# A change to a kernel

A Trainium2 kernel in raw Bass. Each change is traced through the code before it is run; then its result is given, and at the end why.

## The inputs

From the reference program:

~~~python
D_MODEL = 1024
BATCH = 1
SEQ = 512
DEPTH = 2
A_HEAD_DIM = 64
A_Q_HEADS = 8
A_KV_HEADS = 2
WINDOW = 128
ROPE_THETA = 10000.0
B_HEADS = 4
B_HEAD_DIM = 128
B_CONV = 4
B_CHUNK = 64
LRU_WIDTH = D_MODEL
LRU_BLOCKS = 4
LRU_CONV = 4
LRU_C = 8.0
D_FF = 4 * D_MODEL
A_Q_W = A_Q_HEADS * A_HEAD_DIM
A_KV_W = A_KV_HEADS * A_HEAD_DIM
B_W = B_HEADS * B_HEAD_DIM
HYB_SPLITS = (A_Q_W, A_KV_W, A_KV_W, 3 * B_W, B_W, B_HEADS, B_HEADS)
HYB_PROJ = A_Q_W + 2 * A_KV_W + 4 * B_W + 2 * B_HEADS
MIX_W = A_Q_W + B_W
N_HYB = (DEPTH + 1) // 2
N_REC = DEPTH // 2
DN_ALPHA = (2 * DEPTH) ** 0.25
DN_BETA = (8 * DEPTH) ** -0.25
LN_EPS = 1e-5
NORM_EPS = 1e-6
HEAD_DIM = 64
A_GROUPS = ((128, 1), (512, 4), (2048, 16))
A_HEADS_PER_GROUP = 4
A_HEADS = A_HEADS_PER_GROUP * len(A_GROUPS)
A_WIDTH = A_HEADS * HEAD_DIM
B_HEADS_2 = D_MODEL // HEAD_DIM
B_WIDTH = B_HEADS_2 * HEAD_DIM
N_A = DEPTH // 2
N_B = DEPTH - N_A
D_FF_2 = 2816
CONV_W = 3
ROPE_DIM = HEAD_DIM // 4
BLK = 128
def setup_inputs(seed=0):
    out = dict(first_inputs(seed))
    for name, value in second_inputs(seed + 1).items():
        if name != "x":
            out[name + "_2"] = value
    return out
def setup_inputs(seed=0):
    import zlib
    import numpy as np
    out = dict(_drawn_inputs(seed))
    spreads = {}
    factors = {'hyb_sinks': 26.336,
     'hyb_a_log': 3.104,
     'hyb_norm_w': 23.337,
     'rec_b_a': 51.386,
     'rec_b_x': 8.0,
     'conv_b_2': 4.932}
    for name, (base, spread) in spreads.items():
        noise = np.random.default_rng([zlib.crc32(name.encode()), seed]).standard_normal(out[name].shape)
        drawn = base * np.exp(spread * noise) if base else spread * noise
        out[name] = __import__('jax').numpy.asarray(drawn.astype(out[name].dtype))
    for name, factor in factors.items():
        out[name] = (out[name] * factor).astype(out[name].dtype)
    return out
~~~

## The kernel

This version passes the check below. Parts that the changes do not touch are left out, as marked.

~~~python
import numpy as np
import concourse.bass as bass
from concourse import mybir
from contextlib import ExitStack
from itertools import chain
F = mybir.dt.float32
R = mybir.dt.float32r
B16 = mybir.dt.bfloat16
ACT = mybir.ActivationFunctionType
ALU = mybir.AluOpType
AXX = mybir.AxisListType.X
T = 512
# ... lines 13 to 20 left out
VEC_AT = {}
_n = 0
for _name, _k in VEC_SIZES:
# ... lines 24 to 30 stand in the diff
    at, out = 0, {}
    for name, k in parts:
        out[name] = (at, k)
# ... lines 34 to 40 left out
def plan_units():
    plan = [("hyb", i, 8) for i in range(23)] + [("hwo", i, 8) for i in range(8)]
    def mlp(l):
        out = []
        for what, q in MLP_PARTS:
# ... lines 46 to 49 left out
        for what, q in FFN_PARTS:
# ... lines 51 to 70 left out
    def at(self, key, by=1):
        self.n += by
        self.value[key] = self.n
        return self.sem, by
    def at_all(self, keys):
        self.n += len(keys)
        for key in keys:
            self.value[key] = self.n
        return self.sem, len(keys)
class Lane:
    def __init__(self, e):
        self.e, self.met = e, {}
    def wait_ge(self, signal, key):
        if self.e is COUNT:
            return
        value = signal.value[key]
        if self.met.get(signal, 0) < value:
            self.met[signal] = value
            self.e.wait_ge(signal.sem, value)
class Count:
    def then_inc(self, sem, by):
        return self
    def op(self, *args, **kw):
# ... lines 94 to 100 stand in the diff
        def sb(name, shape, dt=F):
            return ctx.enter_context(nc.sbuf_tensor(name, shape, dt))
        signals = []
        def signal(name):
            signals.append(Signal(ctx.enter_context(nc.semaphore("s_" + name))))
# ... lines 106 to 115 left out
        TM = sb("TM", [128, 8, T])
# ... lines 117 to 119 left out
        CST = sb("CST", [128, len(SMALL) * 128])
        COL = sb("COL", [128, 256])
        identb = sb("IDB", [128, 128], B16)[:, :]
        causal = sb("CSL", [128, 128], B16)[:, :]
        VEC = sb("VEC", [128, NVEC])
        PS = [ctx.enter_context(nc.psum_tensor(f"ps{i}", [128, T], F)) for i in range(8)]
        cst = {n: CST[:, 128 * i:128 * i + 128] for i, n in enumerate(SMALL)}
        ident, ones, onesd = cst["ident"], cst["ones"], cst["onesd"]
        EPS5, EPS6 = COL[:, 254:255], COL[:, 255:256]
        S1, S2, RS = TM[:, 0, :], TM[:, 1, :], TM[:, 2, :]
# ... lines 130 to 134 left out
        def vec(name, i=0, n=1, lo=0, hi=128):
            a = VEC_AT[name] + i
            return VEC[lo:hi, a:a + n]
        def c_of(base, at, name, lo=0, hi=128):
            a, k = at[name]
            return base[lo:hi, a:a + k]
        def c0(name, lo=0, hi=128):
            return c_of(Yf, at0, name, lo, hi)
        def c2(name, lo=0, hi=128):
            return c_of(ARf[:, 18 * T:], at2, name, lo, hi)
# ... lines 145 to 155 left out
        for u, (name, at, kb) in enumerate(PLAN):
            UNIT.setdefault(name, []).append(u)
# ... lines 158 to 177 left out
        def split_for(split, lane, us, i, beside=0):
# ... lines 179 to 181 left out
        def split_last(split, lane, us, m, beside, last=True):
# ... lines 183 to 186 left out
        def claim(pe, b):
            for taken, key in pe.until.pop(b, []):
                pe.wait_ge(taken, key)
# ... lines 190 to 195 left out
        def unit(pe, u, b, xh, xl, ready, fill=None):
# ... lines 197 to 219 left out
        def unit_tok(pe, us, banks, ready, strided, fill=None):
            n = len(us)
            slots, w = sorted(u % NW for u in us), 128 * n
            slots = slice(slots[0], slots[-1] + 1, max(slots[-1] - slots[0], 1))
            for b in banks:
                claim(pe, b)
            for u in us:
                pe.wait_ge(w_lo, u)
            for t in range(4):
                c = w * (t % (4 // n))
                out = PS[banks[t * n // 4]][:, c:c + w]
                for k in range(8):
                    tk = slice(t, T, 4) if strided else slice(128 * t, 128 * t + 128)
                    wh = WH[:, slots, 128 * k:128 * k + 128]
                    wl = WL[:, slots, 128 * k:128 * k + 128]
                    pe.wait_ge(*ready[k])
                    pe.e.matmul(out, XH[:, k, tk], wh, start=k == 0, stop=False)
                    pe.e.matmul(out, XL[:, k, tk], wh, start=False, stop=False)
                    mm = pe.e.matmul(out, XH[:, k, tk], wl, start=False, stop=k == 7)
                    if t == 3 and k == 7:
                        mm.then_inc(*unit_done.at_all(us))
                    if fill and k % 2:
                        fill(4 * t + k // 2)
# ... lines 243 to 252 left out
        gate_act, gate_dve, gate_pool = signal("gate_act"), signal("gate_dve"), signal("gate_pool")
        cv_act, cv_dve = signal("cv_act"), signal("cv_dve")
        rp_in, rp_rot, rp_sin, rp_cos, rp_out = [signal("rp_" + n) for n in ("in", "rot", "sin", "cos", "out")]
# ... lines 256 to 262 left out
        def tables(act):
            act.e.preload_act_table_set("natural_log_exp_and_others")
# ... lines 265 to 300 left out
        def stat_act(act, n, m, v, y, ready):
# ... lines 302 to 310 left out
            act.e.activation(TM[:, 6 + m % 2, c], y[:, c], ACT.Square).then_inc(*st_sq.at((n, m, v)))
        def stat_dve(dve, n, m, v, y, mean):
# ... lines 313 to 315 left out
            if m:
# ... lines 317 to 319 left out
                dve.e.tensor_tensor(S2[:, c], S2[:, c], TM[:, 6 + m % 2, c], ALU.add).then_inc(*st_s2.at((n, m, v)))
# ... lines 321 to 336 left out
        def mean_pe(pe, n, v):
# ... lines 338 to 340 left out
            pe.e.matmul(PS[b][:, h], onesd, S1[:, h], start=True, stop=True).then_inc(*st_sum.at((n, v, 1)))
            pe.until[b] = [(ln_c, (n, 7, v))]
        def stats_pe(pe, n, v, mean):
# ... lines 344 to 346 left out
            pe.e.matmul(PS[b][:, h], onesd, S2[:, h], start=True, stop=True).then_inc(*st_sum.at((n, v, 2)))
# ... lines 348 to 385 left out
        def center_dve(dve, n, i, v):
# ... lines 387 to 390 left out
            dve.e.tensor_tensor(TM[:, 3 + i % 3, h], X[:, i, h], PS[b][:, h], ALU.subtract).then_inc(*ln_c.at((n, i, v)))
# ... lines 392 to 431 left out
        def squares_act(act, key):
            for m in range(8):
# ... lines 434 to 437 left out
                act.e.activation(TM[:, 6 + m % 2, :] if m else S1, X[:, m, :], ACT.Square).then_inc(*rs_sq.at((key, m)))
        def squares_dve(dve, key):
            for m in range(1, 8):
# ... lines 441 to 443 left out
                dve.e.tensor_tensor(S1, S1, TM[:, 6 + m % 2, :], ALU.add).then_inc(*rs_sum.at((key, m)))
        def squares_pe(pe, key):
            claim(pe, 4)
            pe.wait_ge(rs_sum, (key, 7))
            pe.e.matmul(PS[4][:, :], onesd, S1, start=True, stop=True).then_inc(*sq_sum.at(key))
# ... lines 449 to 470 left out
        def rms_add_pool(pool, n):
            for v in range(2):
                h = HALF[v]
                for i in ON_POOL[n]:
                    pool.wait_ge(ln_c, (n, "y", i, v))
                    pool.e.tensor_tensor(X[:, i, h], X[:, i, h], TM[:, 3 + i % 3, h], ALU.add).then_inc(*ln_p.at((n, "add", i, v)))
# ... lines 477 to 575 left out
        def start_sp(sp):
            xin = D["x"].rearrange("(k p) t -> p k t", p=128)
            for m in range(8):
                sp.e.dma_start(X[:, m:m + 1, :], xin[:, m:m + 1, :]).then_inc(*x_in[m].at(0, 16))
                if m == 0:
                    sp.e.dma_start(RAW[:, 0, 0:512], D["hyb"][0, :, 0:512]).then_inc(*raw_first.at(0, 16))
                    sp.e.dma_start(RAW[:, 0, 512:1024], D["hyb"][0, :, 512:1024]).then_inc(*raw[0].at(0, 16))
# ... lines 583 to 586 left out
        def start_pool(pool):
            pool.wait_ge(x_in[1], 0)
            pool.e.dma_start(VEC[:, :], D["vec"]).then_inc(*c_vec.at(0, 16))
            pool.e.dma_start(CST[:, :], D["small"]).then_inc(*c_cst.at(0, 16))
            pool.wait_ge(x_in[7], 0)
            pool.e.dma_start(Yf[:, 0:n0], D["c0"]).then_inc(*c_c0.at(0, 16))
        def start_act(act):
            for m in range(8):
                act.wait_ge(x_in[m], 0)
                act.e.activation(XH[:, m, :], X[:, m, :], ACT.Copy).then_inc(*x_hi.at(("hyb", m)))
# ... lines 597 to 606 left out
            act.e.activation(causal, cst["causal"], ACT.Copy).then_inc(*const_b.at(0))
        def start_dve(dve):
            dve.e.memset(EPS5, 1e-5)
            dve.e.memset(EPS6, 1e-6).then_inc(*eps_set.at(0))
            for m in range(8):
                dve.wait_ge(x_hi, ("hyb", m))
                dve.e.tensor_tensor(XL[:, m, :], X[:, m, :], f32(XH[:, m, :]), ALU.subtract).then_inc(*x_lo.at(("hyb", m)))
# ... lines 614 to 621 left out
        def conv_act(act, key, dst, ps, w, taps, first, u):
            act.wait_ge(unit_done, u)
            act.e.activation(dst, ps, ACT.Identity, bias=first, scale=w(taps - 1)).then_inc(*cv_act.at(key))
        def conv_dve(dve, key, dst, ps, w, taps):
            dve.wait_ge(cv_act, key)
            for j in range(taps - 2, -1, -1):
# ... lines 628 to 630 left out
                dve.e.scalar_tensor_tensor(dst[:, s:T], ps[:, 0:T - s], w(j), dst[:, s:T],
                                           ALU.mult, ALU.add).then_inc(*cv_dve.at((key, j)))
        def softplus_act(act, own, out, x, tmp, ready):
            u, w, l, d = tmp
# ... lines 635 to 646 left out
        def softplus_dve(dve, own, out, x, tmp):
            u, w, l, d = tmp
# ... lines 649 to 670 left out
            dve.wait_ge(gate_dve, (own, "l/d"))
            dve.e.tensor_tensor(l, l, u, ALU.mult).then_inc(*gate_dve.at((own, "log1p")))
            yield
# ... lines 674 to 696 stand in the diff
        OUT_BANKS = {"hwo": (4, 5, 6, 7), "rwo": (0, 1, 2, 4), "woa": (4, 5, 6, 7), "wob": (2, 4, 5, 7)}
        def mixed(key):
            return lambda m, v: (x_mix, (key, *earlier(m, v)))
# ... lines 700 to 722 left out
        def mix_out_act(act, name, n, first=True):
            if first:
                tables(act)
# ... lines 726 to 749 left out
        def mlp_act(act, l):
            w1, w2 = UNIT[f"w1_{l}"], UNIT[f"w2_{l}"]
            for what, q in MLP_PARTS:
                o = 16 * (q % 2)
                for m in range(8):
                    if what == "up":
                        u, p = w1[8 * q + m], 8 * q + m - 2
                        split_for(split_hi, act, w1, 8 * q + m, 3)
                        r, h = TM[:, 2 + m % 2, :], TM[:, 4 + m % 2, :]
# ... lines 759 to 883 left out
        def ffn_dve(dve, l, n, take):
            up = UNIT[f"up_{l}"]
            def taps(q, m, s):
                _, blk, pair = ffn_at(q, m, s)
                dst, u = pair[s], TM[:, 6 + s, :]
# ... lines 889 to 903 left out
            for what, q in FFN_PARTS:
                if what == "up":
                    for m in range(PARTS[q]):
                        for s in range(2):
# ... lines 908 to 916 left out
                            dve.e.tensor_tensor(TM[:, 6 + s, :], PS[b][:, :], RS, ALU.mult).then_inc(*f_u.at((l, q, m, s)))
# ... lines 918 to 1023 left out
        QKV, Z, QA = [sl(i) for i in range(12)], [sl(12 + i) for i in range(4)], [sl(16 + i) for i in range(4)]
        KA, VA, GR, BR = sl(20), sl(21), sl(22), sl(23)
        GROW = [sl(24 + i)[32:36, :] for i in range(5)]
        CH = [slice(128 * c, 128 * c + 128) for c in range(4)]
        QKA = QA + [KA]
# ... lines 1029 to 1036 left out
        def hybrid_in_pe(pe):
            us, ready = UNIT["hyb"], ready_of("hyb")
            claim(pe, 0)
            claim(pe, 1)
# ... lines 1041 to 1054 left out
            pe.until[1] = [(cv_dve, (("hyb", 0), 0))]
            for i in range(1, 12):
                b = (i + 1) % 4
                unit_or_done(pe, us[i + 1], b, i + 1 < 2, ready)
                pe.until[b] = [(cv_dve, (("hyb", i), 0))]
            pe.wait_ge(c_cst, 0)
            def norm(m):
                b = 4 + m % 2
                claim(pe, b)
                pe.wait_ge(nm_sq, m)
                pe.e.matmul(PS[b][:, :], ones, TM[:, 2 + m % 2, :], start=True, stop=True).then_inc(*nm_sum.at(m))
# ... lines 1066 to 1072 left out
            def columns():
                claim(pe, 6)
                claim(pe, 7)
                pe.wait_ge(gate_dve, ("decay", 3))
                pe.wait_ge(gate_act, "beta")
                for c, gs in enumerate(CH):
                    pe.e.matmul(PS[6][:, 4 * c:4 * c + 4], GR[32:36, gs], ident[32:36, 32:36], start=True, stop=True)
# ... lines 1080 to 1091 stand in the diff
                        delta_gates_pe(pe, i - 1)
                return fill
            for i in range(5):
                b = (17 + i) % 4
                unit(pe, us[17 + i], b, XHS, XLS, ready, behind(i))
                pe.until[b] = [(rp_in, ("hyb", i))]
# ... lines 1098 to 1104 stand in the diff
                unit(pe, u, b, XHS, XLS, ready)
        def hybrid_in_act(act):
            us = UNIT["hyb"]
# ... lines 1108 to 1113 left out
            def decay():
                tables(act)
# ... lines 1116 to 1120 left out
            for i in range(12):
                split_for(split_hi, act, us, i + 1, 2)
                w = lambda j, i=i: vec("hcw", 4 * i + j)
                conv_act(act, ("hyb", i), QKV[i], PS[(i + 1) % 4][:, :], w, 4, 0.0, us[i + 1])
                if i < 3:
                    act.wait_ge(cv_dve, (("hyb", i), 0))
# ... lines 1127 to 1130 left out
            for i in range(3, 12):
                act.wait_ge(cv_dve, (("hyb", i), 0))
                act.e.activation(QKV[i], QKV[i], ACT.Silu).then_inc(*act_own.at(("silu", i)))
            tables(act)
            act.wait_ge(c_c0, 0)
            act.e.activation(PICK, c0("sel"), ACT.Copy).then_inc(*act_own.at("pick"))
            act.e.activation(slide, c0("slide"), ACT.Copy).then_inc(*act_own.at("slide"))
            def finish(m):
                rs = TM[:, 4 + m % 2, :]
# ... lines 1140 to 1145 left out
            def begin(m):
# ... lines 1147 to 1149 left out
                act.e.activation(TM[:, 2 + m % 2, :], QKV[m], ACT.Square).then_inc(*nm_sq.at(m))
# ... lines 1151 to 1159 left out
            for i in range(5):
# ... lines 1161 to 1163 left out
                rope_act(act, ("hyb", i), us[17 + i], (17 + i) % 4, QKA[i], 0.125 if i < 4 else 1.0)
# ... lines 1165 to 1167 left out
                if i == 1:
                    act.wait_ge(gate_dve, "g columns")
                    act.e.activation(COL[:, 64:80], COL[:, 32:48], ACT.Exp).then_inc(*gate_act.at("columns"))
# ... lines 1171 to 1176 left out
            tables(act)
        def hybrid_in_dve(dve):
            us = UNIT["hyb"]
# ... lines 1180 to 1182 left out
            def decay():
# ... lines 1184 to 1189 left out
                for c, gs in enumerate(CH):
                    dve.e.tensor_tensor_scan(GR[32:36, gs], ones[32:36, :], GROW[0][:, gs], 0.0, ALU.mult, ALU.add).then_inc(*gate_dve.at(("decay", c)))
                    yield
            rows = decay()
            for i in range(12):
                split_for(split_lo, dve, us, i + 1, 2)
                w = lambda j, i=i: vec("hcw", 4 * i + j)
                conv_dve(dve, ("hyb", i), QKV[i], PS[(i + 1) % 4][:, :], w, 4)
# ... lines 1198 to 1222 left out
            def finish(m):
                dve.wait_ge(nm_rs, m)
                if m < 4:
                    dve.e.scalar_tensor_tensor(QKV[m], QKV[m], 128 ** -0.5, TM[:, 4 + m % 2, :], ALU.mult, ALU.mult).then_inc(*nm_out.at(m))
                else:
                    dve.e.tensor_tensor(QKV[m], QKV[m], TM[:, 4 + m % 2, :], ALU.mult).then_inc(*nm_out.at(m))
# ... lines 1229 to 1231 left out
                    finish(m)
                run(cut, 3)
            run(cut)
# ... lines 1235 to 1241 stand in the diff
                    dve.e.tensor_copy(COL[:, 48:64], PS[7][:, 0:16]).then_inc(*gate_dve.at("columns"))
                    for m in norms_beside(4)[0]:
                        finish(m)
                if i == 2:
                    dve.wait_ge(gate_act, "columns")
                    dve.wait_ge(gate_dve, "columns")
# ... lines 1248 to 1254 stand in the diff
            pool.wait_ge(c_c0, 0)
            for i in range(5):
                rope_pool(pool, ("hyb", i), QKA[i], c0("cos"))
# ... lines 1258 to 1263 left out
        def win_p(s, hp):
            return TM[:, s % 3, 256 * hp:256 * hp + win_keys(s)[1]]
        def win_pt(s, hp, x):
            return TM[:, 3 + s % 2, 256 * hp + 128 * x:256 * hp + 128 * x + 128]
# ... lines 1268 to 1270 left out
        def window_pe(pe):
            def scores(s):
# ... lines 1273 to 1275 left out
                pe.wait_ge(rp_out, ("hyb", 4))
                for hp in range(2):
                    if s:
                        pe.wait_ge(at_x, (s - 1, hp))
                    else:
                        claim(pe, 4 + hp)
                    pe.e.matmul(PS[4 + hp][:, 0:nk], identb, slide[:, 256 - nk:256], start=True, stop=False)
                for hp in range(2):
                    lo = 64 * hp
                    pe.e.matmul(PS[4 + hp][:, 0:nk], QA[j][lo:lo + 64, 128 * n:128 * n + 128], KA[lo:lo + 64, 128 * k0:128 * n + 128],
                                start=False, stop=True).then_inc(*at_s.at((s, hp)))
            def turn(s):
                if s:
                    pe.wait_ge(at_e, s - 1)
                else:
                    claim(pe, 6)
                for hp in range(2):
                    pe.wait_ge(at_n, (s, hp))
                    for x in range(win_keys(s)[1] // 128):
                        at = 256 * hp + 128 * x
                        mm = pe.e.transpose(PS[6][:, at:at + 128], win_p(s, hp)[:, 128 * x:128 * x + 128], ident)
                mm.then_inc(*at_t.at(s))
            def out(s):
                j, n = WIN[s]
                k0, nk = win_keys(s)
                if n == 0:
                    if j:
                        pe.wait_ge(at_out, j - 1)
                    else:
                        claim(pe, 7)
                pe.wait_ge(at_e, s)
                pe.wait_ge(ev_act, UNIT["hyb"][22])
                for x in range(nk // 128):
                    for hp in range(2):
                        lo = 64 * hp
                        mm = pe.e.matmul(PS[7][lo:lo + 64, 128 * n:128 * n + 128], VA[:, 128 * (k0 + x) + lo:128 * (k0 + x) + lo + 64],
# ... lines 1312 to 1346 left out
        def window_act(act):
            for i in range(len(WIN) + 3):
# ... lines 1349 to 1353 left out
                if 0 <= i - 2 < len(WIN):
# ... lines 1355 to 1361 left out
                    act.e.activation(TM[:, 3 + s % 2, :].rearrange("p (a b) -> p a b", a=2)[:, :, 0:nk],
# ... lines 1363 to 1383 left out
        spare = [sl(24 + i) for i in range(8)] + [TM[:, 5, :], TM[:, 6, :], TM[:, 7, :], Y[:, 7, :]]
# ... lines 1385 to 1393 left out
        def blocks(t, half=0):
            return t[:, 256 * half:256 * half + 256]
        def by64(t):
            return t.rearrange("p (c i) -> p c i", c=4)
        def level(l):
            return c0("lv")[:, 64 * l:64 * l + 64][:, None, :].broadcast_to([128, 4, 64])
# ... lines 1400 to 1402 left out
        KB = [sl(22), sl(23), TM[:, 2, :], TM[:, 3, :]]
        def delta_gates_pe(pe, h):
            for key, b, rows in (("g", 4, GP), ("b", 5, BP)):
                claim(pe, b)
# ... lines 1407 to 1417 left out
            act.wait_ge(d_dve[h], "dm")
            act.e.activation(d_, d_, ACT.Exp).then_inc(*d_act[h].at("dc"))
        def delta_gates_dve(dve, h):
# ... lines 1421 to 1426 stand in the diff
            dve.e.tensor_scalar(d_, d_, 0.0, None, ALU.min).then_inc(*d_dve[h].at("dm"))
            dve.wait_ge(d_pe[h], "b")
            dve.e.tensor_tensor(KB[h], K, PS[5][:, :], ALU.mult).then_inc(*d_dve[h].at("kb"))
        def delta_gates_pool(pool, h):
            _, _, _, _, _, _, d_, e_, _ = delta_tiles(h)
            pool.wait_ge(d_act[h], "dc")
            pool.e.tensor_tensor(by4(d_), by4(d_), each(c0("mi")), ALU.mult).then_inc(*d_pool[h].at("m1"))
            pool.wait_ge(d_pool[h], "m1")
            pool.e.tensor_tensor(by4(e_), by4(d_), each(c0("ms")), ALU.mult).then_inc(*d_pool[h].at("m2"))
        def delta_pe(pe, h):
# ... lines 1437 to 1442 left out
            def turn(key, a):
                for gs in CH:
                    mm = pe.e.transpose(P[:, gs], a[:, gs], ident)
                mm.then_inc(*did.at(key))
            def halves(key, a, b):
                for c in range(4):
                    for lo in (0, 64):
                        mm = pe.e.matmul(P[lo:lo + 64, 64 * c:64 * c + 64], a(c, lo), b(c, lo), start=True, stop=True)
                mm.then_inc(*did.at(key))
            def block(t, half=0):
                return lambda c, lo: t[lo:lo + 64, 256 * half + 64 * c:256 * half + 64 * c + 64]
            def decays(c, lo):
                return c_[lo:lo + 64, 128 * c + lo:128 * c + lo + 64]
            claim(pe, h)
# ... lines 1457 to 1469 left out
            halves("tf", block(e_, 1), lambda c, lo: ident[lo:lo + 64, lo:lo + 64])
# ... lines 1471 to 1495 left out
            pe.wait_ge(pool, "ka")
# ... lines 1497 to 1520 left out
            pe.e.matmul(P, ones, a_, start=True, stop=True).then_inc(*did.at("n"))
# ... lines 1522 to 1560 left out
            dve.e.tensor_tensor(c_, P, e_, ALU.mult).then_inc(*did.at("at"))
# ... lines 1562 to 1607 left out
                    dve.e.tensor_copy(sn, P[:, 128:256]).then_inc(*did.at(("S", c)))
# ... lines 1609 to 1611 left out
                    dve.e.scalar_tensor_tensor(sn, so, gl[:, c:c + 1], P[:, 128:256], ALU.mult, ALU.add).then_inc(*did.at(("S", c)))
# ... lines 1613 to 1623 left out
        def delta_pool(pool, h):
# ... lines 1625 to 1640 left out
            pool.e.tensor_tensor(by4(a_), by4(K), along(bgcol, h), ALU.mult).then_inc(*did.at("ka"))
# ... lines 1642 to 1676 left out
        def hybrid_mix_dve(dve):
            dve.wait_ge(gate_dve, "beta*g columns")
            hybrid_rounds([delta_dve(dve, h) for h in range(4)], window_dve(dve),
                          lambda n: split_lo(dve, UNIT["hwo"][0] + AHEAD))
        def hybrid_mix_pool(pool):
# ... lines 1682 to 1684 left out
            pool.wait_ge(gate_dve, "beta*g columns")
# ... lines 1686 to 1893 left out
        QKV_UNITS = qkv_units()
        def rotated(what, jb):
            return (DQ if what == "q" else DK)[jb]
        def apart(t, jb):
            return t if jb < 2 else t.rearrange("p (i r) -> p r i", r=4)
        def beside4(t, jb):
            return t if jb < 2 else t.rearrange("p (r i) -> p r i", r=4)
# ... lines 1901 to 1928 left out
        def dil_scores_pe(pe, d):
# ... lines 1930 to 1945 left out
            pe.wait_ge(rp_out, ("dil", "q", jb))
            pe.wait_ge(rp_out, ("dil", "k", jb))
            for i, (n, cols, q, k, k0) in enumerate(blocks):
                for hp in range(2):
                    lo = 64 * hp
# ... lines 1951 to 1955 left out
        def dil_turn_pe(pe, d, hp):
            width = dil_blocks(d)[1]
            if (d, hp) == (0, 0):
                claim(pe, 7)
# ... lines 1960 to 1962 left out
            for x in range(0, width, 128):
                mm = pe.e.transpose(PS[7][:, x:x + 128], dil_p(d, hp)[:, x:x + 128], ident)
# ... lines 1965 to 2008 left out
        def dil_rows_pe(pe, cols, key, ready):
            for g in range(3):
                claim(pe, 4 + g)
                for event in ready:
                    pe.wait_ge(*event)
                for n in range(4):
                    ci = 16 * g + 4 * n
                    mm = pe.e.transpose(PS[4 + g][0:4, 128 * n:128 * n + 128], cols[:, ci:ci + 4], ident)
                mm.then_inc(*dl_p.at((key, g)))
        def dilated_in_pe(pe):
# ... lines 2019 to 2030 stand in the diff
                    turn_values_pe(pe, i - 12)
                if i >= 5:
                    run(steps, 1)
            for i, (us, banks, what, jb) in enumerate(QKV_UNITS):
                if what == "vv":
                    unit_tok(pe, us, banks, ready, False, lambda k, i=i: fill(i, k))
# ... lines 2037 to 2039 left out
                if i >= 3:
                    unit(pe, us[0], banks[0], XHS, XLS, ready, lambda k, i=i: fill(i, k))
# ... lines 2042 to 2053 stand in the diff
            for t in range(4):
                mm = pe.e.transpose(PS[6][:, 128 * t:128 * t + 128], RQ[:, 128 * t:128 * t + 128], ident)
            mm.then_inc(*nm_col.at(0))
            pe.until[6] = [(act_own, "1/rms columns")]
        nm_col, rp_cosd = signal("nm_col"), signal("rp_cosd")
        def turn_values_pe(pe, jb):
            claim(pe, 7)
            pe.wait_ge(dl_e, (7, 1))
            pe.wait_ge(ev_dve, UNIT["qkv"][12 + jb])
            for n in range(4):
                gs = slice(128 * n, 128 * n + 128)
                mm = pe.e.transpose(PS[7][:, gs], turned_values(jb)[:, gs], ident)
            mm.then_inc(*dl_p.at(("v", jb)))
            pe.until[7] = [(dl_e, ("v", jb))]
        def v_pair_act(act, dst, us, banks):
            act.wait_ge(unit_done, us[1])
            if us[0] % NW > us[1] % NW:
                dst = dst[::-1]
            for i, b in enumerate(banks):
                src = PS[b][:, :].rearrange("p (t n c) -> p t n c", t=2, n=2)
                for n in range(2):
                    v = act.e.activation(dst[n][:, 256 * i:256 * i + 256].rearrange("p (t c) -> p t c", t=2), src[:, :, n, :], ACT.Copy)
            v.then_inc(*ev_act.at(us[1]))
        def scaled_pair_act(act, dst, us, banks):
            act.wait_ge(unit_done, us[1])
            act.wait_ge(act_own, "1/rms columns")
            if us[0] % NW > us[1] % NW:
                dst = dst[::-1]
            for t in range(4):
                src = PS[banks[t // 2]][:, :].rearrange("p (t n c) -> p t n c", t=2, n=2)
                for n in range(2):
                    v = act.e.activation(dst[n][:, 128 * t:128 * t + 128], src[:, t % 2, n, :], ACT.Copy, scale=RC[:, t:t + 1])
# ... lines 2086 to 2104 left out
        def dilated_in_act(act):
            us0 = UNIT["qkv"]
            for i, (us, banks, what, jb) in enumerate(QKV_UNITS):
# ... lines 2108 to 2113 left out
                elif what == "v":
# ... lines 2115 to 2123 left out
                    if jb == 3:
# ... lines 2125 to 2127 left out
                        act.wait_ge(rp_out, ("dil", "k", 5))
                        act.wait_ge(rp_cos, ("dil", "k", 5))
# ... lines 2130 to 2132 left out
                        for g in range(3):
                            act.e.activation(WG[g], (c2("cos", 0, 36), c2("sin", 0, 36), DK[5][0:36, :])[g], ACT.Copy, scale=0.0).then_inc(*dl_g.at(("zero", g)))
                else:
                    if i == 8:
                        act.wait_ge(nm_col, 0)
                        act.e.activation(RC, PS[6][:, 0:T:128], ACT.Copy).then_inc(*act_own.at("1/rms columns"))
# ... lines 2139 to 2144 left out
                    rope_act(act, ("dil", what, jb), us[0], banks[0], beside4(rotated(what, jb), jb),
                             0.125 if what == "q" else 1.0, lambda bank, jb=jb: apart(bank, jb))
# ... lines 2147 to 2151 left out
        def dil_max_dve(dve, d):
            jb, ns = DIL[d]
            blocks, width = dil_blocks(d)
            for hp in range(2):
                dve.wait_ge(dl_s, (d, hp))
                if width == 384:
                    dve.e.reduce_max(dil_col(NM, d, hp, 0), PS[4 + hp][:, 0:128], AXX, negate=True)
                    dve.e.reduce_max(dil_col(NM, d, hp, 1), PS[4 + hp][:, 128:384], AXX, negate=True).then_inc(*dl_m.at((d, hp)))
                else:
                    dve.e.reduce_max(dil_col(NM, d, hp, ns[0], len(ns)), PS[4 + hp][:, :].rearrange("p (a b) -> p a b", a=len(ns)),
# ... lines 2162 to 2175 stand in the diff
            def rope(i):
# ... lines 2177 to 2182 stand in the diff
                dve.wait_ge(dve_own, "sin / rms")
                for j in range(3):
                    rope_sin(j)
                _, _, what, jb = QKV_UNITS[2]
                dve.wait_ge(pool_own, "cos / rms")
                dve.e.tensor_tensor(rotated(what, jb), rotated(what, jb), c2("cos"), ALU.mult).then_inc(*rp_cosd.at(("dil", what, jb)))
                for j in (0, 2, 1):
                    rope_add(j)
            def values(us, bank, jb):
                dve.wait_ge(unit_done, us[0])
                dve.e.tensor_tensor(beside4(turned_values(jb), jb), apart(PS[bank][:, :], jb), apart(RQ, jb), ALU.mult).then_inc(*ev_dve.at(us[0]))
# ... lines 2194 to 2201 stand in the diff
                        dil_max_dve(dve, 7)
                    if jb == 3:
                        dil_shift_dve(dve)
# ... lines 2205 to 2207 left out
                        dil_weights_dve(dve)
                        dil_rest_dve(dve)
                    values(us, banks[0], jb)
# ... lines 2211 to 2216 stand in the diff
                        rope(i - 1)
        def by_token(bank, g):
            if g == 0:
# ... lines 2220 to 2271 left out
        def dilated_in_pool(pool):
            pool.wait_ge(c_c2, 0)
            pool.wait_ge(st_r, ("ln", "x"))
            pool.e.tensor_tensor(c2("cos"), c2("cos"), RQ, ALU.mult).then_inc(*pool_own.at("cos / rms"))
            pool.wait_ge(pool_own, "cos / rms")
            for i, (us, banks, what, jb) in enumerate(QKV_UNITS[:12]):
                if i != 2:
                    rope_pool(pool, ("dil", what, jb), beside4(rotated(what, jb), jb), apart(c2("cos"), jb))
        def dilated_mix_pe(pe):
            pe.until[4], pe.until[5], pe.until[6] = [[(dl_r, ("sum", g))] for g in range(3)]
            ahead = beside(pe, UNIT["woa"][:3], OUT_BANKS["woa"], XHS[:6], XLS[:6], ready_of("woa", 6))
            for jb in range(6):
# ... lines 2284 to 2291 left out
                for d in [d for d in range(8) if DIL[d][0] == jb]:
                    for n, cols, q, k, k0 in dil_blocks(d)[0]:
                        nb = (cols.stop - cols.start) // 128
                        for x in range(nb):
                            for hp in range(2):
                                lo = 64 * hp
# ... lines 2298 to 2312 left out
        def dilated_mix_act(act):
            def take(jb):
                act.wait_ge(dl_o, jb)
                act.e.activation(apart(DQ[jb], jb), beside4(PS[jb % 2][:, :], jb), ACT.Copy).then_inc(*dl_v.at(jb))
# ... lines 2317 to 2365 left out
        def fox_scores_pe(pe, s):
            jb, n = FOX[s]
            nk = 128 * (n + 1)
            for hp in range(2):
                lo = 64 * hp
                if s:
                    pe.wait_ge(fx_x, (s - 1, hp))
                else:
                    claim(pe, 4 + hp)
                    pe.wait_ge(pool_own, "ones")
# ... lines 2376 to 2382 left out
            for hp in range(2):
                lo = 64 * hp
# ... lines 2385 to 2397 left out
        def fox_out_pe(pe, jb, ns):
# ... lines 2399 to 2404 left out
            for n in ns:
                s = 4 * jb + n
                for x in range(n + 1):
                    for hp in range(2):
                        lo = 64 * hp
# ... lines 2410 to 2598 left out
        def fox_in_pool(pool):
            pool.wait_ge(unit_done, UNIT["dn6_0"][-1])
            pool.e.memset(ONEB, 1.0).then_inc(*pool_own.at("ones"))
# ... lines 2602 to 2814 left out
        @block.vector
        def _(eng):
            vector_engine(lane(eng))
# ... lines 2818 to 2851 stand in the diff
    slide = np.where((dist >= 0) & (dist < 128), 0, NEG).astype(f)
    dil1 = np.where((dist >= 0) & (dist <= 128), 0, NEG).astype(f)
    dil3 = np.where((k <= q) & ((q - k) % 4 == 0), 0, NEG).astype(f)
# ... lines 2855 to 2857 left out
    row, col = idx[:, None] % 64, np.arange(64)[None, :]
    lv = []
    for l in range(6):
        j, i = (row, col) if l == 0 else (col, row)
        b = 1 << l
        lv.append(((i // (2 * b) == j // (2 * b)) & (i // b % 2 == 1) & (j // b % 2 == 0)).astype(f))
    lv = np.concatenate(lv, 1)
    idc = (row == col).astype(f)
    sel = np.zeros((128, 4, 128), f)
    sel2 = np.zeros((128, 2, 128), f)
    for h in range(4):
        sel[h, h, :] = 1
        sel[32 + h, h, :] = 1
# ... lines 2871 to 2879 stand in the diff
def kernel(**inputs):
    import numpy as _np
    import concourse.bacc as _bacc
    from concourse import mybir as _mybir
    from concourse.bass_utils import run_bass_kernel_spmd as _run
    I = {k: _np.asarray(v) for k, v in inputs.items()}
    f = _np.float32
    def units(w, kb=8):
        K, N = w.shape
        a = w.reshape(K // (128 * kb), kb, 128, N // 128, 128).transpose(0, 3, 2, 1, 4)
        return _np.ascontiguousarray(a).reshape(-1, 128, kb * 128)
    def pad(w, n):
        out = _np.zeros((w.shape[0], n), w.dtype)
# ... lines 2893 to 2896 left out
    w = I["hyb_w_in"][0]
    qa, ka, va, qkv, z, be, al = _np.split(w, [512, 640, 768, 2304, 2816, 2820], axis=1)
    small = _np.zeros((1024, 128), w.dtype)
# ... lines 2900 to 2906 stand in the diff
    A["hwo"] = units(_np.concatenate([wa, w[512:]], axis=0))
    for l in range(2):
        A[f"w1_{l}"] = units(I["mlp_w1"][l])
        A[f"w2_{l}"] = units(I["mlp_w2"][l])
        up = I["w_up_2"][l].reshape(1024, 2, 22, 128).transpose(0, 2, 1, 3).reshape(1024, 5632)
# ... lines 2912 to 2916 left out
    for w in (I["rec_w_a"][0], I["rec_w_x"][0]):
        a = w.reshape(4, 2, 128, 2, 128).transpose(0, 3, 2, 1, 4).reshape(2, 4, 128, 256)
        g.append(a.transpose(0, 2, 1, 3).reshape(2, 128, 1024))
    A["rwg"] = _np.ascontiguousarray(_np.stack(g, 1).reshape(4, 128, 1024))
# ... lines 2921 to 2928 left out
    def cols(v):
        return _np.ascontiguousarray(v.reshape(-1, 128).T)
    def taps(v):
        return v.reshape(v.shape[0], -1, 128).transpose(2, 1, 0).reshape(128, -1)
    def at(v, lo):
        out = _np.zeros((128, 1), f)
        out[lo:lo + v.shape[0], 0] = v
        return out
# ... lines 2937 to 2946 left out
    A["small"], A["c0"], A["c2"] = shape_constants()
# ... lines 2948 to 2956 left out
~~~

## The check

Each version is built for the chip and then run in the instruction-level simulator with its race detector on. The run must end, and the outputs must be finite and agree with the reference within bounds. A version can fail by a data race, a semaphore race, a deadlock, NaN or inf, wrong values, a read of memory that it has not written, or a refusal by the build. The simulator fills memory that was never written with NaN and refuses most reads of bytes that still belong to an earlier tile.

## Change 1, to the kernel above

~~~diff
--- before.py
+++ after.py
@@ -24,7 +24,9 @@
     VEC_AT[_name] = _n
     _n += _k
 NVEC = _n
-SMALL = ["ident", "onesd", "ones", "rot1", "rot2", "causal"]
+SMALL = ["ident", "onesd", "ones", "causal"]
+SWAP16 = [i ^ 16 for i in range(32)]
+SWAP8 = [i ^ 8 if i < 16 else i for i in range(32)]
 C0 = [("cos", 512), ("sin", 512), ("mi", 128), ("ms", 128), ("lv", 384), ("idc", 64), ("sel", 512), ("slide", 256)]
 C2 = [("cos", 512), ("sin", 512), ("dil1", 256), ("dil3", 128), ("sel2", 256)]
 def places(parts):
@@ -94,7 +96,7 @@
         return self
     matmul = transpose = activation = tensor_tensor = tensor_scalar = scalar_tensor_tensor = op
     tensor_copy = tensor_tensor_scan = reciprocal = reduce_max = reduce_sum = memset = op
-    dma_start = preload_act_table_set = op
+    dma_start = preload_act_table_set = stream_shuffle = op
 COUNT = Count()
 def build_program(nc, D):
     with ExitStack() as ctx:
@@ -674,23 +676,18 @@
             dve.wait_ge(gate_dve, (own, "log1p"))
             dve.e.scalar_tensor_tensor(out, x, 0.0, l, ALU.max, ALU.add).then_inc(*gate_dve.at((own, "out")))
             yield
-        def rope_pe(pe, key, u, b, dst, rot):
-            pe.until[b] = [(rp_in, key)]
-            rope_rot_pe(pe, key, dst, rot)
-        def rope_rot_pe(pe, key, dst, rot, b=6):
-            claim(pe, b)
-            pe.wait_ge(rp_in, key)
-            pe.e.matmul(PS[b][:, :], rot, dst, start=True, stop=True).then_inc(*rp_rot.at(key))
-            pe.until[b] = [(rp_sin, key)]
         def rope_act(act, key, u, b, dst, scale, view=lambda bank: bank):
             act.wait_ge(unit_done, u)
             act.e.activation(dst, view(PS[b][:, :]), ACT.Copy, scale=scale).then_inc(*rp_in.at(key))
         def rope_pool(pool, key, dst, cos):
             pool.wait_ge(rp_rot, key)
             pool.e.tensor_tensor(dst, dst, cos, ALU.mult).then_inc(*rp_cos.at(key))
+        def rope_turn_dve(dve, key, dst, tmp, swap):
+            dve.wait_ge(rp_in, key)
+            dve.e.stream_shuffle(tmp, dst, swap).then_inc(*rp_rot.at(key))
         def rope_dve(dve, key, dst, sin, tmp):
             dve.wait_ge(rp_rot, key)
-            dve.e.tensor_tensor(tmp, PS[6][:, :], sin, ALU.mult).then_inc(*rp_sin.at(key))
+            dve.e.tensor_tensor(tmp, tmp, sin, ALU.mult).then_inc(*rp_sin.at(key))
             dve.wait_ge(rp_sin, key)
             dve.wait_ge(rp_cos, key)
             dve.e.tensor_tensor(dst, dst, tmp, ALU.add).then_inc(*rp_out.at(key))
@@ -1080,12 +1077,8 @@
                     mm = pe.e.matmul(PS[7][:, 4 * c:4 * c + 4], BR[0:4, gs], ident[0:4, 0:4], start=True, stop=True)
                 mm.then_inc(*pe_own.at("columns"))
                 pe.until[6], pe.until[7] = [(gate_dve, "g columns")], [(gate_dve, "columns")]
-            def rotate(i):
-                rope_rot_pe(pe, ("hyb", i), QKA[i], cst["rot1"])
             def behind(i):
                 def fill(k):
-                    if k == 3 and i:
-                        rotate(i - 1)
                     if k == 3 and i == 0:
                         columns()
                     if k == 5 and i:
@@ -1098,7 +1091,7 @@
                 if i == 0:
                     for m in norms_beside(4)[0]:
                         norm(m)
-            unit_tok(pe, us[22:], (2,), ready, False, lambda k: rotate(4) if k == 5 else None)
+            unit_tok(pe, us[22:], (2,), ready, False)
             pe.until[2] = [(ev_act, us[22])]
         def unit_or_done(pe, u, b, done, ready):
             if not done:
@@ -1235,7 +1228,7 @@
             for i in range(5):
                 split_for(split_lo, dve, us, 17 + i)
                 if i:
-                    rope_dve(dve, ("hyb", i - 1), QKA[i - 1], c0("sin"), TM[:, (i - 1) % 2, :])
+                    rope_turn_dve(dve, ("hyb", i - 1), QKA[i - 1], TM[:, (i - 1) % 2, :], SWAP16)
                 if i == 0:
                     dve.wait_ge(pe_own, "columns")
                     dve.e.tensor_copy(COL[:, 32:48], PS[6][:, 0:16]).then_inc(*gate_dve.at("g columns"))
@@ -1248,7 +1241,9 @@
                     dve.e.tensor_tensor(COL[:, 64:80], COL[:, 64:80], COL[:, 48:64], ALU.mult).then_inc(*gate_dve.at("beta*g columns"))
                 if i:
                     delta_gates_dve(dve, i - 1)
+                    rope_dve(dve, ("hyb", i - 1), QKA[i - 1], c0("sin"), TM[:, (i - 1) % 2, :])
             split_for(split_lo, dve, us, 22)
+            rope_turn_dve(dve, ("hyb", 4), QKA[4], TM[:, 0, :], SWAP16)
             rope_dve(dve, ("hyb", 4), QKA[4], c0("sin"), TM[:, 0, :])
         def hybrid_in_pool(pool):
             pool.e.memset(Yf[:, 2560:3072], 0.0).then_inc(*pool_own.at("no pieces"))
@@ -1421,6 +1416,7 @@
             _, _, K, _, _, _, d_, _, _ = delta_tiles(h)
             kt = COL[:, 100 + 4 * h:104 + 4 * h]
             dve.wait_ge(d_pe[h], "g")
+            dve.wait_ge(gate_dve, "g columns")
             dve.e.tensor_tensor(kt, PS[4][:, 127:T:128], gcol[:, :, h], ALU.subtract)
             dve.e.tensor_tensor(by4(d_), by4(PS[4][:, :]), along(gcol, h), ALU.subtract).then_inc(*d_dve[h].at("d0"))
             dve.wait_ge(d_dve[h], "d0")
@@ -2019,12 +2015,9 @@
             ready = ready_of("qkv")
             first_three_pe(pe, UNIT["qkv"], "qkv", norm_behind(pe, 3))
             steps = dil_steps_pe(pe)
-            rope_mid = []
             def fill(i, k):
                 if (i, k) == (4, 1):
                     squares_pe(pe, "ln")
-                if k in {3: (), 4: (2, 4, 6), 5: (1, 4)}.get(i, (3,)) and rope_mid:
-                    rope_rot_pe(pe, *rope_mid.pop(0))
                 if (i, k) == (7, 6):
                     norm_columns_pe(pe)
                 if k == 5 and i >= 14:
@@ -2042,12 +2035,8 @@
                 if what == "v":
                     pe.until[banks[0]] = [(ev_dve, us[0])]
                 else:
-                    key = ("dil", what, jb)
-                    pe.until[banks[0]] = [(rp_in, key)]
-                    rope_mid.append((key, rotated(what, jb), cst["rot2"], ROT_BANK(i)))
+                    pe.until[banks[0]] = [(rp_in, ("dil", what, jb))]
             run(steps)
-        def ROT_BANK(i):
-            return (6, 5, 7)[i] if i < 3 else 6
         def norm_columns_pe(pe):
             claim(pe, 6)
             pe.wait_ge(st_r, ("ln", "x"))
@@ -2162,14 +2151,19 @@
                                      AXX, negate=True).then_inc(*dl_m.at((d, hp)))
         def dilated_in_dve(dve):
             us0, sin = UNIT["qkv"], c2("sin")
+            def rope_tmp(i):
+                return TM[:, 3 + i if i < 3 else 6 + i % 2, :]
+            def rope_turn(i):
+                _, _, what, jb = QKV_UNITS[i]
+                rope_turn_dve(dve, ("dil", what, jb), rotated(what, jb), rope_tmp(i), SWAP8)
             def rope_sin(i):
                 _, _, what, jb = QKV_UNITS[i]
-                key, tmp = ("dil", what, jb), TM[:, 3 + i if i < 3 else 6 + i % 2, :]
+                key, tmp = ("dil", what, jb), rope_tmp(i)
                 dve.wait_ge(rp_rot, key)
-                dve.e.tensor_tensor(beside4(tmp, jb), beside4(PS[ROT_BANK(i)][:, :], jb), apart(sin, jb), ALU.mult).then_inc(*rp_sin.at(key))
+                dve.e.tensor_tensor(beside4(tmp, jb), beside4(tmp, jb), apart(sin, jb), ALU.mult).then_inc(*rp_sin.at(key))
             def rope_add(i):
                 _, _, what, jb = QKV_UNITS[i]
-                key, dst, tmp = ("dil", what, jb), rotated(what, jb), TM[:, 3 + i if i < 3 else 6 + i % 2, :]
+                key, dst, tmp = ("dil", what, jb), rotated(what, jb), rope_tmp(i)
                 dve.wait_ge(rp_sin, key)
                 dve.wait_ge(rp_cosd if i == 2 else rp_cos, key)
                 dve.e.tensor_tensor(dst, dst, tmp, ALU.add).then_inc(*rp_out.at(key))
@@ -2177,6 +2171,8 @@
                 rope_sin(i)
                 rope_add(i)
             def first_three():
+                for j in range(3):
+                    rope_turn(j)
                 dve.wait_ge(c_c2, 0)
                 dve.wait_ge(st_r, ("ln", "x"))
                 dve.e.tensor_tensor(sin, sin, RQ, ALU.mult).then_inc(*dve_own.at("sin / rms"))
@@ -2194,8 +2190,9 @@
             for i, (us, banks, what, jb) in enumerate(QKV_UNITS):
                 split_for(split_lo, dve, us0, us[0] - us0[0], 3)
                 if what == "vv":
+                    rope_turn(11)
+                    dil_max_dve(dve, 6)
                     rope(11)
-                    dil_max_dve(dve, 6)
                     split_lo(dve, us[1] + AHEAD)
                 elif what == "v":
                     if jb == 2:
@@ -2211,6 +2208,8 @@
                 else:
                     if i == 3:
                         first_three()
+                    if i > 3:
+                        rope_turn(i - 1)
                     if 5 <= i < 11:
                         dil_max_dve(dve, i - 5)
                     if i > 3:
@@ -2818,34 +2817,25 @@
         @block.gpsimd
         def _(eng):
             gpsimd_engine(lane(eng))
+PAIRED = [lo + 32 * half + i for lo in (0, 16) for half in (0, 1) for i in range(16)]
 def shape_constants():
     f = np.float32
     idx = np.arange(128)
-    small = np.zeros((6, 128, 128), f)
+    small = np.zeros((4, 128, 128), f)
     small[0] = np.eye(128)
     small[1] = 1.0 / 1024
     small[2] = 1.0
-    for i in range(128):
-        j = i % 64
-        if j < 32:
-            small[3, i + 32, i] = -1
-        else:
-            small[3, i - 32, i] = 1
-        if j < 8:
-            small[4, i + 8, i] = -1
-        elif j < 16:
-            small[4, i - 8, i] = 1
     NEG = -1e30
-    small[5] = np.where(idx[None, :] <= idx[:, None], 0, NEG)
+    small[3] = np.where(idx[None, :] <= idx[:, None], 0, NEG)
     small = small.transpose(1, 0, 2).reshape(128, -1)
-    def tables(half, theta):
+    def tables(half, theta, order):
         inv = (f(theta) ** (-np.arange(half, dtype=f) / f(half))).astype(f)
         ang = (np.arange(T, dtype=f)[:, None] * inv[None, :]).astype(f)
         cos, sin = np.ones((64, T), f), np.zeros((64, T), f)
         for k in range(2 * half):
             cos[k] = np.cos(ang[:, k % half])
-            sin[k] = np.sin(ang[:, k % half])
-        return np.tile(cos, (2, 1)), np.tile(sin, (2, 1))
+            sin[k] = np.sin(ang[:, k % half]) * (-1 if k < half else 1)
+        return np.tile(cos[order], (2, 1)), np.tile(sin[order], (2, 1))
     q, k = idx[:, None], idx[None, :]
     k2 = np.arange(256)[None, :]
     dist = q + 128 - k2
@@ -2871,9 +2861,9 @@
         sel[64 + h, h, :] = 1
         for lo in (0, 32):
             sel2[lo + h, h // 2, 64 * (h % 2):64 * (h % 2) + 64] = 1
-    cos, sin = tables(32, 10000.0)
+    cos, sin = tables(32, 10000.0, PAIRED)
     c0 = dict(cos=cos, sin=sin, mi=mi, ms=ms, lv=lv, idc=idc, sel=sel.reshape(128, -1), slide=slide)
-    cos, sin = tables(8, 500000.0)
+    cos, sin = tables(8, 500000.0, np.arange(64))
     c2 = dict(cos=cos, sin=sin, dil1=dil1, dil3=dil3, sel2=sel2.reshape(128, -1))
     return small, *(np.ascontiguousarray(np.concatenate([c[n] for n, _ in parts], 1), dtype=f)
                     for c, parts in ((c0, C0), (c2, C2)))
@@ -2900,7 +2890,8 @@
     small[:, 0:4] = be
     small[:, 32:36] = al
     order = [h for j in range(4) for h in (j, 4 + j)]
-    qa = qa.reshape(1024, 8, 64)[:, order].reshape(1024, 512)
+    qa = qa.reshape(1024, 8, 64)[:, order][:, :, PAIRED].reshape(1024, 512)
+    ka = ka.reshape(1024, 2, 64)[:, :, PAIRED].reshape(1024, 128)
     A["hyb"] = units(_np.concatenate([small, qkv, z, qa, ka, va], axis=1))
     w = I["hyb_w_out"][0]
     wa = w[:512].reshape(8, 64, 1024)[order].reshape(512, 1024)
~~~

### Trace

1. Hunks in order.
 - `SMALL` shrinks from 6 to 4 tables, and `SWAP16` and `SWAP8` appear.
 - `Count` gains `stream_shuffle`.
 - `rope_pe` and `rope_rot_pe` go. `rope_turn_dve` comes, and `rope_dve` reads `tmp` in place of `PS[6]`.
 - Hybrid PE loses `rotate`.
 - Hybrid DVE puts the turn first, then `delta_gates_dve`, then `rope_dve`.
 - `delta_gates_dve` gains a wait on `gate_dve` "g columns".
 - Dilated PE loses its rotations and `ROT_BANK` (banks 5, 6, 7).
 - Dilated DVE gains `rope_turn`, and `dil_max_dve(dve, 6)` moves ahead of `rope(11)`.
 - The host tables change sign and order, and the `qa` and `ka` columns are permuted by `PAIRED`.

2. Is the hybrid rotation the same function? `PAIRED` puts dims 0-15 at positions 0-15, 32-47 at 16-31, 16-31 at 32-47 and 48-63 at 48-63. `i ^ 16` inside each 32 sends position 0 to 16, so dim 0 meets dim 32. Position 40 (dim 24) meets position 56 (dim 56). The old `small[3, i + 32, i] = -1` gave out[i] = -x[i+32] for i < 32. The new sine is multiplied by -1 for `k < half` before `sin[order]`, so the sign follows the dim. Cos is reordered by the same list, and `np.tile` covers the second head.

3. Does the permutation leak? QA and KA meet only in the scores matmul, over `lo:lo + 64`, and both were permuted by `PAIRED`. A dot product ignores a common permutation. `va` and the `hyb_w_out` rows stay in the old order, and they carry values only. The values agree.

4. Dilated rotation: half = 8. `SWAP8` swaps 0-7 with 8-15 in every 32 partitions, so partitions 32-47 are swapped too. Head positions 32-47 have sin = 0, and their shuffled values are finite, so the product is 0. Positions 0-7 carry -sin. That equals the old `small[4]`.

5. `SMALL` holds ident, onesd, ones, causal. `small[0..3]` are eye, 1/1024, 1.0 and the mask, with `np.zeros((4, 128, 128))`. `CST` is sized from `len(SMALL)`. No printed reader of `rot1` or `rot2` remains. The left-out lines cannot be checked for one.

6. Is the new operand legal? `stream_shuffle(tmp, dst, swap)` runs on VectorE, SBUF to SBUF, at partitions 0-127, with a 32-entry mask. The Trainium skill, in "VectorE: DVE Perf Modes", lists STREAM_SHUFFLE as a 32-way permute with an fp32 rate. Both swaps stay inside 32 partitions, so nothing crosses a quadrant. The following multiply has two SBUF inputs, both starting at partition 0, so the different-quadrant hang does not arise.

7. Same-engine read after write: that page warns that DVE order alone does not make one safe. The shuffle does `.then_inc(*rp_rot.at(key))` and the multiply is preceded by `dve.wait_ge(rp_rot, key)`. The add waits on `rp_sin`. Pool overwrites `dst` only after `pool.wait_ge(rp_rot, key)`, which now means the shuffle has finished reading. For unit 2 the DVE itself multiplies by cos, after `rope_sin(2)` has waited on `rp_rot`. Closed.

8. Hybrid DVE at i=1: `rope_turn_dve` 0 waits `rp_in` 0 and writes TM[0]. `delta_gates_dve(0)` then waits `d_pe[0]` "g" and "g columns". Formerly the waits of `rope_dve` stood between the column copy of i=0 and the read of `gcol`, and the added wait replaces them. Does the read of K, written by DVE `finish`, lose its cover too? `KB[h]` is computed after `dve.wait_ge(d_dve[h], "d0")`, an increment of a later DVE instruction than `finish`, so the earlier write is complete. TM[0] is not among the printed destinations of `delta_gates_dve` (KB is sl 22, sl 23, TM 2, TM 3). `delta_tiles` is left out.

9. Can that order deadlock? DVE i=1 now needs PE to reach k=5 of unit 18. That unit claims bank 2 and needs splits already issued by `split_for` at the top of the loop. PE no longer waits `rp_in` at k=3. Middle trip i=3: the turn of 2 needs `rp_in` 2 from ACT after unit 19, and `rope_dve` 2 needs `rp_cos` 2 from Pool, which needs that turn. The last is the turn of 4, then rope 4, with Pool's `rope_pool` 4 between them. No backward edge appears. Pool's left-out lines near 1258 may interleave gates, yet those rest on `dm` of an earlier DVE step.

10. Does PE lose an ordering that its `rp_in` wait gave? `delta_gates_pe` at k=5 may read PICK, written by ACT before the norms. PE has already waited `nm_sq`, incremented by ACT after "pick". The window scores read `slide`, and `rp_out` 4 follows DVE's `rp_in` wait, hence ACT's earlier write. DVE's read of `c0("sin")` is covered by that same `rp_in`, since ACT waited `c_c0` earlier. The other rows read by `delta_gates_pe` have left-out waits.

11. Banks: `until[6]` is no longer `rp_sin`. After `columns` it is "g columns", which window `turn` claims. In the dilated stage the scores claim 4 and 5, `norm_columns_pe` claims 6 and the first turn claims 7, popping whatever readers remain. No reader of the removed rotation output is left.

12. Dilated `first_three` at i=3: the shuffles write TM 3, 4, 5 before `st_r`. Might Pool still be reading `TM[:, 3 + i % 3, h]` for the norm? Unit 0 finishes only after every k block of X was split, each after its norm, and `rp_in` follows `unit_done`. That chain closes it. For i=4, `rope_turn(3)` writes TM 7 after `first_three` waited `st_r`, which follows the squares' use of TM 6 and 7. Waiting `rp_in` 0..2 before `st_r` adds no cycle, as PE's `squares_pe` comes at (4, 1) without any turn.

13. The moved `dil_max_dve(dve, 6)`: does chunk 6 need rope 11, unit ("k", 5)? PE scores wait `rp_out` of q and k for `jb`. `DIL` is left out. Width 384 (128 + 256) occurs for the plain 128-window blocks, so jb 0 and 1 take two chunks each (0-3), and jb 2..5 one each. Chunk 6 is then jb 4, roped at units 8 and 10, done by i=11. Chunk 7 alone is jb 5, taken at "v", after `rope(11)`. TM 7 is held over a reduction that writes only NM. No cycle on this count.

14. Weighing: no printed line gives a fault. The riskiest new access is the shuffle into TM 3-5 ahead of `st_r`, closed by `dve.wait_ge(rp_in, key)`. Next come chunk 6 ahead of rope 11 and transitive orders in left-out lines. The forecast is a pass, with a race the likeliest alternative.

Verdict before the run: it passes the check (chance of passing: 80 in 100).

### Result

The version passed the check.

## Why change 1 passed

A near version failed with a data race:

~~~text
RaceCondition: Single-core race (core 0)
READ(COL) without proper synchronization with prior op WRITE(COL) which is DVE instruction #101, but this READ is only synchronized with DVE instructions through #99.
Prior Instruction I-18233 : DVE TensorCopy wait:S[s_pe_own]>=1 out=[dt.float32@COL_set+32:[[256, 128], [1, 16]]] in=[dt.float32@ps6_set:[[512, 128], [1, 16]]]  update:S[s_gate_dve]++1
Current Instruction I-18244 : DVE TensorTensor wait:S[s_d_pe0]>=1 out=[dt.float32@COL_set+100:[[256, 128], [1, 4]]] in=[dt.float32@ps4_set+127:[[512, 128], [128, 4]], dt.float32@COL_set+32:[[256, 128], [4, 4]]] op=AluOpType.subtract 
~~~

From that version to this one:

~~~diff
--- before.py
+++ after.py
@@ -1417,4 +1417,5 @@
             kt = COL[:, 100 + 4 * h:104 + 4 * h]
             dve.wait_ge(d_pe[h], "g")
+            dve.wait_ge(gate_dve, "g columns")
             dve.e.tensor_tensor(kt, PS[4][:, 127:T:128], gcol[:, :, h], ALU.subtract)
             dve.e.tensor_tensor(by4(d_), by4(PS[4][:, :]), along(gcol, h), ALU.subtract).then_inc(*d_dve[h].at("d0"))
~~~

The easiest place to break is `delta_gates_dve` for head 0. The change puts it before `rope_dve` at `i == 1`. Its first subtract reads `gcol[:, :, h]`, the COL columns from 32 that DVE's `dve.e.tensor_copy(COL[:, 32:48], PS[6][:, 0:16])` wrote at `i == 0`.

In the earlier kernel `rope_dve` came first. Its `dve.wait_ge(rp_sin, key)` waited on the increment of a later DVE instruction, so the copy was already complete. After the reorder `rope_turn_dve` stands in its place, and it waits on ACT's `rp_in`. The wait on `d_pe[h]` "g" does not cover the copy either.

The near version's message shows this. I-18233 writes COL+32 and updates `s_gate_dve`. I-18244 waits on `s_d_pe0`, reads COL+32 and is synchronized with DVE only through #99, while the copy is #101. The one added line, `dve.wait_ge(gate_dve, "g columns")`, names that copy's own increment.

The deciding rule comes from the message: queue order on DVE does not order a write before a read. "VectorE: DVE Perf Modes" says the same of the chip, where a same-engine read after write can be stale. The near version on a chip: not run.

The trace in hindsight. The forecast was right. Step 8 decided it: it saw that the waits of `rope_dve` had covered the column copy and that "the added wait replaces them"; the near version's message confirms it. Step 13 rested on a guess at `DIL`, and steps 9, 10, 11 and 12 partly on left-out lines. The pass settles for the simulator that chunk 6 does not wait on rope 11, that the turns before `st_r` neither deadlock nor race over TM 3 to 5, and that no printed or unseen reader of `rot1` or `rot2` broke the build. The values in steps 2 to 4 also hold within the check's bounds.

To carry over. When an operation is moved ahead of a block on the same VectorE queue, list the block's waits on DVE's own increments and check that each earlier DVE write that the moved operation reads is still waited for.
